# A change to a kernel

A Trainium2 kernel in raw Bass. Each change is traced through the code before it is run; then its result is given, and at the end why.

## The inputs

From the reference program:

~~~python
D_MODEL = 1024
BATCH = 1
SEQ = 256
DEPTH = 2
HEAD_DIM = 64
MIX_WIDTH = D_MODEL
N_HEADS_A = (MIX_WIDTH // 2) // (2 * HEAD_DIM)
DV_A = 2 * HEAD_DIM
N_HEADS_B = (MIX_WIDTH // 2) // HEAD_DIM
DILATED_PATTERNS = ((128, 1), (512, 4), (2048, 16))
N_HEADS_C = (MIX_WIDTH // 2) // HEAD_DIM
MOBA_BLOCK = 256
MOBA_TOPK = 3
MOBA_Q_CHUNK = 16
N_HEADS_D = (MIX_WIDTH // 2) // HEAD_DIM
FORGET_BIAS_INIT = 4.0
Q_BLOCK = 128
NUM_BUCKETS = 32
MAX_DISTANCE = 128
N_BIAS_HEADS = max(N_HEADS_A + N_HEADS_B, N_HEADS_C)
D_FF = -(-8 * D_MODEL // (3 * 256)) * 256
LN_EPS = 1e-5
DEEPNORM_ALPHA = (2 * DEPTH) ** 0.25
DEEPNORM_BETA = (8 * DEPTH) ** -0.25
ATTN_SCALE = HEAD_DIM ** -0.5
AB_SIZES = [N_HEADS_A * 2 * HEAD_DIM, N_HEADS_A * 2 * HEAD_DIM, N_HEADS_A * DV_A,
            N_HEADS_B * HEAD_DIM, N_HEADS_B * HEAD_DIM, N_HEADS_B * HEAD_DIM]
CD_SIZES = [N_HEADS_C * HEAD_DIM] * 3 + [N_HEADS_D * HEAD_DIM] * 3 + [N_HEADS_D]
IN_AB = sum(AB_SIZES)
NA_KH = 8
def setup_inputs(seed=0):
    out = dict(first_inputs(seed))
    for name, value in second_inputs(seed + 1).items():
        if name != "x":
            out[name + "_2"] = value
    return out
def setup_inputs(seed=0):
    import zlib
    import numpy as np
    out = dict(_drawn_inputs(seed))
    spreads = {}
    factors = {'b_ada': 3.955,
     'diff_subln_g': 8.0,
     'forget_b': 32.056,
     'b_ada_2': 2.797,
     'norm_g_2': 8.0,
     'qk_norm_g_2': 8.0,
     'na_rpb_2': 8.0,
     'wa_sink_2': 8.0}
    for name, (base, spread) in spreads.items():
        noise = np.random.default_rng([zlib.crc32(name.encode()), seed]).standard_normal(out[name].shape)
        drawn = base * np.exp(spread * noise) if base else spread * noise
        out[name] = jnp.asarray(drawn.astype(out[name].dtype))
    for name, factor in factors.items():
        out[name] = (out[name] * factor).astype(out[name].dtype)
    return out
~~~

## The kernel

This version passes the check below. Parts that the changes do not touch are left out, as marked.

~~~python
from contextlib import ExitStack
import numpy as np
import concourse.bass as bass
from concourse import mybir
F32 = mybir.dt.float32
F32R = mybir.dt.float32r
ALU = mybir.AluOpType
ACT = mybir.ActivationFunctionType
AX = mybir.AxisListType
P = 128
D = 1024
NT = D // P
T = 256
# ... lines 14 to 16 left out
HD = 64
# ... lines 18 to 24 left out
SCALE = HD ** -0.5
LAMBDA_INIT = 0.8 - 0.6
NA_H = 8
RPB_H, RPB_W = 15, 31
NEG = -1e30
BIAS_L = 384
# ... lines 31 to 34 left out
NA_ROWS, NA_WIDTH = 7, 128
NA_LINE = 2 * NA_H * NA_ROWS * NA_WIDTH
T5_COPIES = 16
def shape_constants():
# ... lines 39 to 42 left out
    half = np.arange(P) // HD
# ... lines 44 to 87 left out
    def __init__(self, sem, credit=0):
        self.sem, self.total, self.credit = sem, credit, credit
    def take(self, n):
        at = self.total
# ... lines 92 to 104 left out
def each(eng, lo, hi, unroll, body, chain=None, links=0):
    for s in range(lo, hi):
        body(At(None, s, 1, 1))
class Chain:
    def __init__(self, eng, sem):
        self.eng, self.sem, self.k, self.reg, self.per = eng, sem, 0, None, 0
# ... lines 111 to 119 left out
    def wait(self, k):
        self.eng.wait_ge(self.sem, self.reg * self.per + k if self.reg is not None else k)
    def link(self, ins):
        self.wait(self.mark(ins))
class Chunk:
    def __init__(self, n, kind, weight, k0, kt, c0, cw, order):
        self.n, self.kind, self.weight = n, kind, weight
# ... lines 127 to 131 left out
class Stage:
    def __init__(self, kind, *, ada=None, bias=None, bias_in=None, chunks=None, diff=None,
                 first=None, gain=None, gain_b=None, gate=None, groups=None, h_wait=None, half=None, hidden=None,
                 hi=None, host=None, items=None, koff=None, ktile=None, last_ln=None, layer=None, hosted=None,
                 mm=None, n=None, name=None, nblk=None, need=None, normed=None, o_wait=None, out=None, pairs=None,
                 q_in=None, qoff=None, qtile=None, ready=None, rmm=None, ro=None, root=None, rows=None, sums=None, scale=None,
                 shift=None, silu=None, sink=None, sq=None, steps=None, take=None, unroll=None, vblk=None,
                 vcol=None, vrow=None, vw=None, what=None, x=None, x_out=None, a32=None, halves=None, sub=None):
        self.kind, self.ada, self.bias, self.bias_in = kind, ada, bias, bias_in
        self.chunks, self.diff, self.first, self.gain, self.gain_b = chunks, diff, first, gain, gain_b
        self.gate, self.groups, self.h_wait, self.half, self.hidden = gate, groups, h_wait, half, hidden
        self.hi, self.host, self.items, self.koff, self.ktile = hi, host, items, koff, ktile
        self.last_ln, self.layer, self.hosted, self.mm, self.n = last_ln, layer, hosted, mm, n
        self.name, self.nblk, self.need, self.normed, self.o_wait, self.out = name, nblk, need, normed, o_wait, out
        self.pairs, self.q_in, self.qoff, self.qtile, self.ready = pairs, q_in, qoff, qtile, ready
        self.rmm, self.ro, self.root, self.rows, self.sums, self.scale = rmm, ro, root, rows, sums, scale
# ... lines 148 to 159 left out
        self.chunks, self.host, self.grp = chunks, host, grp
# ... lines 161 to 174 left out
def _build(nc, ctx, a, c, out):
    def sem(name):
        return ctx.enter_context(nc.semaphore(name))
    def sb(name, shape, dt=F32):
        return ctx.enter_context(nc.sbuf_tensor(name, shape, dt))
    X = sb("X", [P, NT, 2 * T])
# ... lines 181 to 188 left out
    ident = sb("ident", [P, P])
    ones = sb("ones", [P, P])
    head_sum = sb("head_sum", [P, 32])
    rotate = sb("rotate", [P, P])
    SILU_C = sb("silu_c", [P, 24])
    C_COLS = sb("c_cols", [P, 24])
# ... lines 195 to 197 left out
    E_COLS = sb("head_gain_cols", [P, 9])
# ... lines 199 to 202 left out
    SINK = sb("sink", [P, 16])
# ... lines 204 to 207 left out
    NSINK = sb("neg_sink", [P, 16])
    MX = sb("min_part", [P, 4])
    NM = sb("neg_max", [P, 4])
# ... lines 211 to 216 left out
    def region(name, shape, dt=F32, at=None):
        size = 4 * int(np.prod(shape[1:]))
        if at is None:
            at = used["at"]
            used["at"] = at + (size + 31) // 32 * 32
        return nc.alloc_sbuf_tensor_at(name, shape, dt, offset=at)
    AH = region("hidden_hi", [P, NF, 2 * T], F32R)
    AL = region("hidden_lo", [P, NF, 2 * T], F32R)
    used["at"] = base
    QB = region("q", [P, 8, 2 * T])
    KB = region("k", [P, 8, 2 * T])
    VB = region("v", [P, 4 * 640])
    PR = region("probs", [P, 4, 512])
    PT = region("probs_turned", [P, 4, 4, P])
    BT = region("bias", [P, 4096])
    o_at = used["at"]
    OF = region("o_diff", [P, 4, T])
    COS = region("cos", [P, T], at=o_at)
    SIN = region("sin", [P, T], at=o_at + 4 * T)
    dup = [region(f"dup{k}", [P, P], at=o_at + 8 * T + 4 * P * k) for k in range(2)]
    CAUSAL = region("causal", [P, T])
    NEIGH = region("neighbour", [P, T])
    WINDOW = region("window", [P, 2, T])
# ... lines 240 to 246 stand in the diff
    T5MASK = region("t5_mask", [N_T5, BIAS_L])
    T5ROW = region("t5_rows", [N_T5, BIAS_L])
    RPB = region("rpb_rows", [NA_H, 2, NA_ROWS, NA_WIDTH])
    LROW = region("lambda_rows", [P, 4, HD])
    LPROD = region("lambda_prod", [P, 2, HD])
    FRAW = region("forget_raw", [P, KC, 8])
    assert used["at"] <= nc.sbuf_usable_end
    OUTR = XIN
# ... lines 255 to 264 left out
    BANK = [ctx.enter_context(nc.psum_tensor(f"bank{b}", [P, 512], F32)) for b in range(8)]
    PAIR = [(BANK[0], BANK[1]), (BANK[2], BANK[3])]
    B_T, B_STAT, B_ADA = (BANK[4], BANK[5]), BANK[6], BANK[7]
    B_O = (BANK[6], BANK[7])
    t5_dram = nc.dram_tensor("t5_skew", (T5_COPIES, N_T5, BIAS_L), F32, kind="Internal").ap()
    na_lines = nc.dram_tensor("na_lines", (2 * NA_H, NA_ROWS * NA_WIDTH), F32, kind="Internal").ap()
    na_dram = nc.dram_tensor("na_skew", (64, NA_LINE), F32, kind="Internal").ap()
    landed = [sem(f"chunk_landed{i}") for i in range(RAW)]
    hi_done = sem("hi_done")
    lo_done = (sem("lo_done_even"), sem("lo_done_odd"))
    piece_used = Tally(sem("piece_used"), SPLIT)
    ada_used, ada_sum, ada_out = sem("ada_used"), sem("ada_sum"), sem("ada_out")
# ... lines 277 to 283 stand in the diff
    lam_sum, lam_exp = sem("lambda_sums"), sem("lambda_exp")
    h_ready = Tally(sem("h_ready"), 2)
    mod_src, mod_hi, mod_t2 = Tally(sem("mod_src")), Tally(sem("mod_hi")), Tally(sem("mod_t2"), 2)
    centred = Tally(sem("centred"))
    stat_in, stat_mm = Tally(sem("stat_in")), Tally(sem("stat_mm"), 2)
# ... lines 289 to 307 left out
    credited = [piece_used, ev_act, ev_dve, h_ready, mod_t2, act32, stat_mm, act_ready,
                 exp_done, copied, o_done, qn_read]
    CHUNKS, PIECES, GROUPS, ADA = [], [], [], []
    W = {"ada": [a["w_ada"][0], a["w_ada"][1], a["w_ada_2"][0], a["w_ada_2"][1]]}
# ... lines 312 to 314 left out
    def chunk(kind, w, k0, kt, c0, cw=CW, order=None):
        ch = Chunk(len(CHUNKS), kind, w, k0, kt, c0, cw, order)
# ... lines 317 to 334 left out
        m, at = ch.order
# ... lines 336 to 338 left out
        ch = chunk("a", view(W["ada"][m]), AK * (k % AG), AK, AW * (k // AG), AW, order=(m, k // AG))
# ... lines 340 to 346 left out
    ROUNDS = ((8, 9, 12), (10, 11, 4, 5), (6, 7, 0, 1), (2, 3))
# ... lines 348 to 363 left out
        kind = it.what[0]
# ... lines 365 to 371 left out
    def ada_run(n):
        add("ada", chunks=[ada_chunk() for _ in range(n)], hosted=len(ADA))
    def need(ada, last):
        n = sum(ADA_CHUNKS[:ada]) + D // CW * (last + 1)
        assert n <= len(ADA), (n, len(ADA))
        return n // AG
    def mod(kind, ada, shift, scale, n, gain=None, gain_b=None, last_ln=False):
        s = add(kind, ada=ada, shift=shift, scale=scale, n=n, gain=gain, gain_b=gain_b, last_ln=last_ln,
                need=None if last_ln else need(ada, max(shift, scale)))
        if kind != "mod":
# ... lines 382 to 388 left out
        if not last_ln:
            s.src = mod_src.take(8) if kind != "mod" else None
            s.hi, s.t2, s.h = (t.take(8) for t in (mod_hi, mod_t2, h_ready))
    def ffn(w_in, w_out, n, ada, gate, half, hosted, first):
        steps, host = [], hosted
        for s in range(NF // 2):
            g = chunk("g", view(w_in), 0, KC, CW * s)
            a1 = ada_chunk() if host and len(ADA) < sum(ADA_CHUNKS) else None
            u = chunk("g", view(w_in), 0, KC, DFF + CW * s)
            steps.append(Step(g=g, u=u, host=a1, gg=group("act"), ug=group("dve")))
        done = len(ADA) if steps[-1].host is None and host else None
# ... lines 400 to 402 left out
        for m in range(4):
            cs = [chunk("g", view(w_out), k, min(KC, NF - k), CW * m) for k in range(0, NF, KC)]
            groups.append(Rows(chunks=cs, host=ada_chunk() if steps[-1].host and m < 3 else None,
                               grp=group("dve")))
        add("proj", n=n, groups=groups, ada=ada, gate=gate, half=half, hidden=True, first=first,
            ready=act_ready.total, x_out=x_ready.take(1),
            need=need(ada, gate))
# ... lines 410 to 416 stand in the diff
    def qkv(w, items, n, hosted, q_n, layer):
        st = add("qkv", n=n, items=[], ready=h_ready.total, first=n == T, layer=layer)
        for c0, what in items:
# ... lines 420 to 426 left out
        st.done = ev_act.total
        if layer >= 2:
            st.sq, st.sums, st.root, st.rstd = qn_sq.take(13), qn_sums.take(13), qn_root.take(4), qn_rstd.take(4)
            st.rows = {t: q_n if t < 8 else n for t in range(13)}
# ... lines 431 to 436 left out
        st.hosted = len(ADA)
        state.update(q_in=st.done, normed=None, hosted=st.hosted)
    def heads(qtile, ktile, vcol, out, bias, sink=None, diff=False, nblk=lambda qt: 4, qoff=0, koff=0, vblk=0,
              vrow=640, vw=P):
        return [Half(n=0, p=p, qt=qt, nb=nblk(qt), q=qtile(p), k=ktile(p), qoff=qoff, koff=koff, vblk=vblk,
                     vcol=vcol(p), vw=vw, vrow=vrow, bias=bias and (lambda hh, p=p, qt=qt: bias(p, hh, qt)),
                     sink=None if sink is None else sink(p), diff=diff, out=out(p))
                for p in range(4) for qt in range(2)]
    def attention(halves, sub=None):
        s = add("attn", halves=halves, sub=sub, **state)
        s.bias_in = bias_in.total
        for n, h in enumerate(halves):
# ... lines 449 to 451 left out
            h.sk = sink_done.take(2) if h.sink is not None else None
# ... lines 453 to 456 left out
        for n, h in enumerate(halves):
# ... lines 458 to 460 left out
        at = 0
# ... lines 462 to 464 left out
    def causal_heads(q, k, vcol, out_tile, bias, diff=False):
        return heads(lambda p: q + p, lambda p: k + p, lambda p: vcol + P * p, lambda p: out_tile + p, bias,
                     diff=diff, nblk=lambda qt: qt + 1, vrow=D)
# ... lines 468 to 472 left out
    add("setup")
    ada_run(8)
    mod("mod", 0, 0, 1, T)
# ... lines 476 to 482 stand in the diff
    w_out(a["w_o"][0], T, 0, 2, True, 4)
    mod("ln", 0, 3, 4, T, gain=0, gain_b=32)
    ffn(a["w_ffn_in"][0], a["w_ffn_out"][0], T, 0, 5, False, True, True)
    mod("ln", 1, 0, 1, T, gain=8, gain_b=40)
# ... lines 487 to 493 stand in the diff
    FORGET = PLAN[-1].halves[8:]
    w_out(a["w_o"][1], T, 1, 2, True, 3)
    mod("ln", 1, 3, 4, T, gain=16, gain_b=48)
    ffn(a["w_ffn_in"][1], a["w_ffn_out"][1], T, 1, 5, False, True, True)
    mod("ln", 1, 0, 0, T, gain=24, gain_b=56, last_ln=True)
    for l in range(DEPTH):
        last = l == DEPTH - 1
        n = 2 * T
        mod("rms", 2 + l, 0, 1, n, gain=64 + 24 * l)
        ffn(a["w_ffn_up_2"][l, 0], a["w_ffn_down_2"][l, 0], n, 2 + l, 2, True, True, False)
        mod("rms", 2 + l, 3, 4, n, gain=64 + 24 * l + 8)
# ... lines 505 to 521 left out
        mod("rms", 2 + l, 6, 7, n2, gain=64 + 24 * l + 16)
        ffn(a["w_ffn_up_2"][l, 1], a["w_ffn_down_2"][l, 1], n2, 2 + l, 8, True, True, False)
    add("finish")
    assert len(ADA) == sum(ADA_CHUNKS), len(ADA)
# ... lines 526 to 533 left out
        ch = p.chunk
# ... lines 535 to 547 left out
    def wait_slot(eng, at, f):
        if f(at.u).n < RAW:
            return
        before = lambda s: CHUNKS[f(s).n - RAW]
        if before(at.u).kind == "g":
            wait_split(eng, at, lambda s: before(s).pieces[-2])
            if at.reg is not None:
                eng.sem_inc(sp_waited, 1)
# ... lines 556 to 558 left out
        if at.reg is not None:
            eng.sem_inc(sp_waited, 1)
# ... lines 561 to 563 left out
    def wait_apart(eng, on, value, count):
        eng.wait_ge(on, value)
        eng.sem_inc(count, 1)
    block = ctx.enter_context(nc.Block())
    @block.sync
    def _(sp):
        def load(at, f):
            ch = f(at.u)
            wait_slot(sp, at, f)
            src = ch.weight[:, ch.k0:ch.k0 + ch.kt, bass.ds(at(lambda s: f(s).c0), ch.cw)]
            sp.dma_start(raw_ap(ch.n, ch.kt, ch.cw), src).then_inc(landed[ch.n % RAW], 16)
# ... lines 575 to 586 left out
        def bias(s, part, parts):
# ... lines 588 to 593 left out
            if s.what == "t5":
                h0, n = s.rows
                tiles = [(CAUSAL[:, :], c["neg_causal"])]
                for r in range(0, P, T5_COPIES):
                    src = bass.AP(t5_dram.tensor, h0 * BIAS_L + P - 1 - r,
                                  [[N_T5 * BIAS_L - 1, T5_COPIES], [BIAS_L, n], [1, T]])
                    tiles.append((BT[r:r + T5_COPIES, 0:n * T].rearrange("p (h k) -> p h k", h=n), src))
            else:
                tiles, row = [], NA_ROWS * NA_WIDTH
                for q in range(4):
                    half, qt = q % 2, q // 2
                    for h in range(NA_H):
                        src = bass.AP(na_dram.tensor, (s.layer * NA_H + h) * row + (3 - q) * NA_WIDTH + 63,
                                      [[NA_LINE - 1, 64], [NA_WIDTH, 4], [1, 64]])
                        dst = BT[64 * half:64 * half + 64, 512 * h + T * qt:512 * h + T * qt + T]
                        tiles.append((dst.rearrange("p (i k) -> p i k", i=4), src))
                if part == 0:
                    for dst, src in ((SPREAD, c["head_spread"]), (COS[:, :], c["cos"]), (SIN[:, :], c["sin"]),
                                     (dup[0][:, :], c["dup0"]), (dup[1][:, :], c["dup1"])):
                        sp.dma_start(dst, src).then_inc(spread_in, 16)
                tiles += [(NEIGH[:, :], c["neg_neighbour"]), (WINDOW[:, :, :].rearrange("p q k -> p (q k)"), c["neg_window"])]
            for dst, src in tiles[len(tiles) * part // parts:len(tiles) * (part + 1) // parts]:
                sp.dma_start(dst, src).then_inc(bias_in.sem, 16)
        for s, after in zip(PLAN, PLAN[1:] + [None]):
# ... lines 618 to 641 left out
    def _(pool):
        chain = Chain(pool, pool_chain)
        def const(dst, src):
            pool.dma_start(dst, src).then_inc(const_in, 16)
        def setup():
            for t in credited:
                pool.sem_inc(t.sem, t.credit)
# ... lines 649 to 663 left out
            for l in range(2):
                src = RPB[:, l, :, :].rearrange("h i w -> h (i w)")
                pool.dma_start(na_lines[l * NA_H:(l + 1) * NA_H, :], src).then_inc(skew_out, 16)
            pool.dma_start(FRAW[:, :, :], view(a["w_in_cd"][0])[:, :, 3 * D:3 * D + 8]).then_inc(fg_in, 16)
# ... lines 668 to 689 left out
        for s in PLAN:
            if s.kind == "setup":
                setup()
            elif s.kind in ("mod", "ln", "rms") and not s.last_ln:
# ... lines 694 to 698 left out
                    pool.dma_start(sel, c["neg_select"].rearrange("h (a p) -> h a p", a=8)).then_inc(fg_sel, 16)
                pool.wait_ge(fg_cum, 2)
                pool.dma_start(CUMS[1], CUMS[0]).then_inc(fg_sel, 16)
# ... lines 702 to 707 stand in the diff
    def _(pe):
        closed, one = {"at": 0}, At(None, 0, 1, 1)
        def mm(o, w, x, start, stop):
# ... lines 711 to 715 left out
        def ada(at, f):
# ... lines 717 to 721 left out
        def sum_rows(g):
            nv = vectors(ADA[AG * g])
# ... lines 724 to 726 left out
            for j in range(AW // P):
                for v in range(nv):
                    ins = mm(B_ADA[:, j * nv + v:j * nv + v + 1],
                             ACC[:, g % 2, v, j * P:(j + 1) * P], ones[:, 0:1], True, True)
# ... lines 731 to 736 left out
        def features(at, f, grp, kt_all, k_base, xh, xl, n, width=2, left=None, ready=None, hook=None):
            ch = f(at.u)
            for i, pc in enumerate(ch.pieces):
# ... lines 740 to 766 left out
        def modulated(last):
            return lambda kk: pe.wait_ge(h_ready.sem, last - NT + kk + 1)
        def qk_norm(s, i, j):
            for what in QK_AT.get((i, j), ()):
# ... lines 771 to 779 left out
                elif kind in ("spread", "rope", "dup"):
                    pe.wait_ge(qn_read.sem, s.take[what] - 1)
                    o = B_T[s.take[what] % 2]
                    if kind == "spread":
# ... lines 784 to 786 left out
                        rows = slice(32 * k, 32 * k + 32)
# ... lines 788 to 795 left out
        def qkv(s):
            for i, it in enumerate(s.items):
# ... lines 798 to 817 left out
                if it.host:
                    ada(one, lambda _: it.host)
            if s.hosted:
                close(s.hosted)
        def ffn_in(s):
            def step(at, ready=None):
                wait_bank(at, lambda k: s.steps[k].gg)
                features(at, lambda k: s.steps[k].g, s.steps[at.u].gg, KC, 0, HH, HL, s.n, ready=ready)
                if s.steps[at.u].host:
                    ada(at, lambda k: s.steps[k].host)
# ... lines 828 to 833 left out
        def proj(s, norm):
            xh, xl, kt = (AH, AL, NF) if s.hidden else (HH, HL, NT)
# ... lines 836 to 840 left out
            def two(at):
                for b in range(2):
                    grp = lambda k: s.groups[2 * k + b]
                    wait_bank(at, lambda k: grp(k).grp)
                    for j in range(len(grp(0).chunks)):
                        features(at, lambda k: grp(k).chunks[j], grp(at.u).grp, kt, KC * j, xh, xl, s.n,
                                 ready=hidden if s.hidden and at.u == 0 and b == 0 else None)
                    if grp(at.u).host:
                        ada(at, lambda k: grp(k).host)
                    if b or at.u:
                        sums(norm, 2 * at.u + b - 1, s.groups[2 * at.u + b - 1].grp.done)
            for k in range(2):
                two(At(None, k, 1, 1))
# ... lines 854 to 860 stand in the diff
                ins = pe.transpose(BANK[0][:, at:at + n], r[:, :], ident[0:n, 0:n])
                at += n
# ... lines 863 to 878 stand in the diff
                    if done:
                        pe.wait_ge(ev_dve.sem, done)
                    ins = mm(B_STAT[:, 0:s.n], ones[:, :], X[:, t, 0:s.n], t == 0, t == NT - 1)
                    if t == NT - 1:
# ... lines 883 to 885 left out
        def squares(s, t, bank):
            pe.wait_ge(stat_in.sem, s.stat_in + t + 1)
            mm(bank[:, 0:s.n], ones[:, :], T1[:, t % 2, 0:s.n], t == 0, t == NT - 1).then_inc(stat_mm.sem, 1)
        def busy(n):
            for _ in range(n):
                mm(B_T[1][:, 0:P], ident[:, :], ones[:, :], True, True)
        def stats(s, before):
# ... lines 893 to 895 left out
                sums(s, m)
            if s.kind == "ln":
                busy(4)
# ... lines 899 to 904 stand in the diff
                nk, at = P * h.nb, h.qoff + P * h.qt
                forget = h in FORGET
                if h is FORGET[0]:
# ... lines 908 to 910 left out
                o = [BANK[2 * (h.n % 2) + hh] for hh in range(2)]
                for hh in range(2):
                    half = slice(HD * hh, HD * hh + HD)
                    ins = mm(o[hh][:, 0:nk], QB[half, h.q, at:at + P], KB[half, h.k, h.koff:h.koff + nk], True,
# ... lines 915 to 927 left out
            def turn(h):
                for k in range(h.slots):
# ... lines 930 to 932 left out
                    for hh in range(h.units) if h.slots == 1 else (k,):
                        pe.wait_ge(probs.sem, h.pb + hh + 1)
                        for b in range(h.nb):
                            ins = pe.transpose(bank[:, col:col + P], PR[:, 2 * (h.n % 2) + hh, P * b:P * b + P],
                                               ident[:, :])
# ... lines 938 to 953 left out
            def sub_sums():
                for j in range(2):
                    pe.wait_ge(sub_sq, j + 1)
                    pe.wait_ge(copied.sem, s.sub_cp + j - 1)
                    mm(B_T[(s.sub_cp + j) % 2][:, :], ones[:, :], T1[:, j, :], True, True).then_inc(sub_mm, 1)
            pe.wait_ge(ev_act.sem, s.q_in)
# ... lines 960 to 981 left out
        for before, s, after in zip([None] + PLAN, PLAN, PLAN[1:] + [None]):
            if s.kind == "setup":
                setup()
            elif s.kind == "ada":
                for ch in s.chunks:
                    ada(one, lambda _, ch=ch: ch)
# ... lines 988 to 1001 left out
    def _(act):
        chain = Chain(act, act_chain)
        late = list(range(SPLIT))
        one = At(None, 0, 1, 1)
        def split(at, f):
# ... lines 1007 to 1010 left out
            act.activation(WH[:, p.g % SPLIT, 0:p.kt * CW].rearrange("p (t n) -> p t n", n=CW),
                           raw_ap(ch.n, ch.kt, CW)[:, p.k0:p.k0 + p.kt, :], ACT.Copy).then_inc(hi_done, 1)
        def flush():
            while late:
                g = late.pop(0)
                split(one, lambda _: PIECES[g])
        def used(at, f):
            act.wait_ge(piece_used.sem, at(lambda s: f(s).g + SPLIT + 1))
# ... lines 1019 to 1030 stand in the diff
            rows(ROWS[3][32:64, :], a["ln_b"].rearrange("l j (t p) -> (l j t) p", p=P))
            rows(ROWS[3][64:112, :], a["norm_g_2"].rearrange("l j (t p) -> (l j t) p", p=P))
# ... lines 1033 to 1055 stand in the diff
        def squares(s, m, done):
            if s.kind == "rms":
                act.wait_ge(ev_dve.sem, done)
                for t in (2 * m, 2 * m + 1):
                    square(s, t)
        def stats(s, before):
            act.wait_ge(x_ready.sem, s.x)
            for t in range(6 if s.kind == "rms" and before.kind == "proj" else 0, NT):
# ... lines 1064 to 1066 left out
            act.wait_ge(stat_mm.sem, s.stat + NT)
            bank, eps = (B_T[0], EPS[:, 0:1]) if s.kind == "ln" else (B_STAT, EPS[:, 1:2])
            act.activation(RB[:, 0:s.n], bank[:, 0:s.n], ACT.Sqrt, bias=eps, scale=1.0 / D).then_inc(rstd_sq.sem, 1)
        def modulate(s):
            act.wait_ge(ada_out, s.need)
            ad = AD[s.ada]
            def tile(at):
                par, t = at.u % 2, at(lambda k: k)
                if s.kind != "mod":
                    act.wait_ge(mod_src.sem, at(lambda k: s.src + k + 1))
                wait_apart(act, h_ready.sem, at(lambda k: s.h + k - 1), act_waited)
                for v in range(s.n // T):
                    cols = slice(v * T, v * T + T)
                    src = T1[:, par, cols] if s.kind == "rms" else \
                        X[:, bass.ds(t, 1), cols].rearrange("p o n -> p (o n)")
                    sc = GS[:, bass.ds(t, 1), v] if s.kind == "rms" else ad[:, bass.ds(at(lambda k: 8 * s.scale + k), 1), v]
                    sh = ad[:, bass.ds(at(lambda k: 8 * s.shift + k), 1), v]
                    ins = act.activation(T2[:, par, cols], src, ACT.Identity, bias=sh, scale=sc)
                ins.then_inc(mod_t2.sem, 1)
            each(act, 0, 8, 2, tile)
        def qk_squares(s, it):
            pair = PAIR[it.grp.n % 2]
            for j, t in enumerate(item_tiles(it)):
                (r, k), w = place(t), s.rows[t]
# ... lines 1091 to 1093 left out
        def qk_roots(s, i, j):
            for kind, r in QK_AT.get((i, j), ()):
                if kind == "sums":
                    rows = slice(0, 32 * len(ROUNDS[r]))
# ... lines 1098 to 1102 left out
        def qkv(s):
            if s.layer == 0:
                act.wait_ge(skew_out, 48)
            for i, it in enumerate(s.items):
# ... lines 1107 to 1115 left out
                if kind in "qk":
                    dst, t = (QB if kind == "q" else KB), it.what[1]
# ... lines 1118 to 1133 left out
                ins.then_inc(ev_act.sem, 1)
        def ffn_in(s):
            n = s.n
            def hidden_hi(at):
                t = at(lambda k: 2 * k)
                wait_apart(act, act32.sem, at(lambda k: s.a32 + k + 1), act_waited)
                act.activation(AH[:, bass.ds(t, 2), 0:n], T2[:, :, 0:n], ACT.Copy).then_inc(act_hi.sem, 1)
            def step(at):
# ... lines 1142 to 1147 left out
                act.activation(T1[:, 1, 0:n], PAIR[gg.n % 2][1][:, 0:n], ACT.Silu).then_inc(silu_g.sem, 1)
                act.wait_ge(silu_g.sem, at(lambda k: s.silu + k + 1))
                act.sem_inc(ev_act.sem, 1)
# ... lines 1151 to 1168 left out
        def attn(s):
# ... lines 1170 to 1186 left out
            def copy(h):
                for k in range(h.slots):
# ... lines 1189 to 1195 left out
                    act.activation(PT[:, slot % 4, 0:nb, :], bank[:, 0:P * nb].rearrange("p (b n) -> p b n", n=P),
                                   ACT.Copy).then_inc(copied.sem, 1)
# ... lines 1198 to 1202 left out
            def sub_roots():
# ... lines 1204 to 1209 left out
                act.sem_inc(sub_rt, 1)
            exp(hs[0])
            for i, h in enumerate(hs):
# ... lines 1213 to 1219 left out
        for before, s, after in zip([None] + PLAN, PLAN, PLAN[1:] + [None]):
            if s.kind == "setup":
                setup()
            elif s.kind == "ada":
                flush()
            elif s.kind in ("mod", "ln", "rms"):
                if s.kind != "mod":
# ... lines 1227 to 1232 stand in the diff
                ffn_in(s)
            elif s.kind == "proj":
                proj(s, after)
            elif s.kind == "attn":
                attn(s)
            elif s.kind == "finish":
                for b in (0, 2):
                    act.wait_ge(out_mm, b + 1)
                    act.activation(OUTR[:, b // 2, 0:512], BANK[b][:, :], ACT.Copy).then_inc(out_cp, 1)
    @block.vector
    def _(dve):
        chain = Chain(dve, dve_chain)
# ... lines 1245 to 1249 left out
        def flush():
            while late:
                g = late.pop(0)
                split(one, lambda _: PIECES[g])
        def used(at, f):
            dve.wait_ge(piece_used.sem, at(lambda s: f(s).g + SPLIT + 1))
        def ada(at, f, part=0, parts=1):
# ... lines 1257 to 1265 left out
            for k in range(AK * part // parts, AK * (part + 1) // parts):
                for v in range(nv):
                    acc = ACC[:, g % 2, v, :]
                    i = first + k if ch.order[0] < 2 else 8 + 2 * (first + k) + v
                    if first + k == 0:
                        ins = dve.tensor_scalar(acc, w[:, k, :], SILU_C[:, i:i + 1], None, ALU.mult)
                    else:
                        chain.wait(closed["acc"][v])
                        ins = dve.scalar_tensor_tensor(out=acc, in0=w[:, k, :], scalar=SILU_C[:, i:i + 1], in1=acc,
                                                       op0=ALU.mult, op1=ALU.add)
                    closed["acc"][v] = chain.mark(ins)
            if part == parts - 1:
                chain.wait(closed["acc"][nv - 1])
                dve.sem_inc(ada_used, 1)
        def ahead_of(at, f, host=None, hook=None):
            n = len(f(at.u).pieces)
            for i in range(n):
                ahead(at, lambda k: f(k).pieces[i], split, late)
                if host:
                    ada(at, host, i, n)
# ... lines 1286 to 1291 left out
        def columns(g):
            m, at = ADA[AG * g].order
            nv, n = vectors(ADA[AG * g]), AW // P
# ... lines 1295 to 1297 left out
            if nv == 2:
                b = b[:, :, None].broadcast_to([P, n, 2])
                o, i = AD[m][:, n * at:n * at + n, :], B_ADA[:, 0:2 * n].rearrange("p (c v) -> p c v", v=2)
            else:
                o, i = AD[m][:, n * at:n * at + n, 0], B_ADA[:, 0:n]
            dve.tensor_tensor(o, i, b, ALU.add).then_inc(ada_out, 1)
        def setup():
            dve.memset(ZERO[:, :], 0.0)
# ... lines 1306 to 1332 stand in the diff
            chain.link(dve.tensor_tensor(LPROD[:, :, :], pairs[:, :, 0, :], pairs[:, :, 1, :], ALU.mult))
            dve.tensor_reduce(LAM[:, 0:2], LPROD[:, :, :], AX.X, ALU.add).then_inc(lam_sum, 1)
            dve.wait_ge(lam_exp, 1)
            ins = dve.scalar_tensor_tensor(out=LAM[:, 4:5], in0=LAM[:, 3:4], scalar=LAMBDA_INIT, in1=LAM[:, 2:3],
                                           op0=ALU.subtract, op1=ALU.subtract)
            chain.link(ins)
            dve.wait_ge(fg_hi, 1)
# ... lines 1340 to 1346 stand in the diff
            n, ad = s.n, AD[s.ada]
            rms = s.kind == "rms"
            if rms:
                nv = n // T
                g = G_COLS[:, s.gain:s.gain + 8][:, :, None].broadcast_to([P, 8, nv])
                chain.link(dve.tensor_tensor(GS[:, :, 0:nv], ad[:, 8 * s.scale:8 * s.scale + 8, 0:nv], g, ALU.mult))
            if s.kind == "ln":
                dve.wait_ge(mean_mm.sem, s.mean + 1)
                for t in range(NT):
                    dve.scalar_tensor_tensor(out=X[:, t, 0:n], in0=B_STAT[:, 0:n], scalar=-1.0 / D, in1=X[:, t, 0:n],
                                             op0=ALU.mult, op1=ALU.add).then_inc(centred.sem, 1)
                dve.wait_ge(centred.sem, s.cen + NT)
            if s.kind != "mod":
                dve.wait_ge(rstd_sq.sem, s.rstd + 1)
                chain.link(dve.reciprocal(RB[:, 0:n], RB[:, 0:n]))
            linked = s.kind == "ln"
            def tile(at):
                par, t = at.u % 2, at(lambda k: k)
                x = flat(X[:, bass.ds(t, 1), 0:n])
                if s.kind != "mod":
                    if not s.last_ln:
                        dve.wait_ge(mod_t2.sem, at(lambda k: s.t2 + k - 1))
                    ins = dve.tensor_tensor(T1[:, par, 0:n], x, RB[:, 0:n], ALU.mult)
                    if rms:
                        ins.then_inc(mod_src.sem, 1)
                    else:
                        chain.link(ins)
                        ins = dve.tensor_scalar(x, T1[:, par, 0:n],
                                                G_COLS[:, bass.ds(at(lambda k: s.gain + k), 1)],
                                                G_COLS[:, bass.ds(at(lambda k: s.gain_b + k), 1)], ALU.mult, ALU.add)
                        if s.last_ln:
                            return
                        ins.then_inc(mod_src.sem, 1)
                    dve.wait_ge(mod_src.sem, at(lambda k: s.src + k + 1))
                for v in range(n // T):
                    cols = slice(v * T, v * T + T)
                    src = T1[:, par, cols] if rms else flat(X[:, bass.ds(t, 1), cols])
# ... lines 1384 to 1390 left out
        def ffn_in(s):
            n = s.n
            def step(at):
# ... lines 1394 to 1403 left out
                dve.sem_inc(ev_dve.sem, 1)
# ... lines 1405 to 1407 left out
        def proj(s):
            n, ad = s.n, AD[s.ada]
            dve.wait_ge(ada_out, s.need)
            for m, g in enumerate(s.groups):
# ... lines 1412 to 1434 left out
                dve.sem_inc(g.grp.tally.sem, 1)
            dve.sem_inc(x_ready.sem, 1)
# ... lines 1437 to 1448 left out
        def forget_cum():
# ... lines 1450 to 1455 left out
            chain.link(dve.drain())
# ... lines 1457 to 1460 left out
            dve.tensor_scalar(NCUM[0], CUM[0], -1.0, None, ALU.mult).then_inc(fg_cum, 1)
        def qk_norm(s, i, j):
            for what in QK_AT.get((i, j), ()):
                kind, t = what
                if kind == "recip":
                    rows = slice(0, 32 * len(ROUNDS[t]))
                    dve.wait_ge(qn_root.sem, s.root + t + 1)
                    dve.reciprocal(RB[rows, :], RB[rows, :]).then_inc(qn_rstd.sem, 1)
# ... lines 1469 to 1490 left out
        def attn(s):
            dve.wait_ge(bias_in.sem, s.bias_in)
            hs = s.halves
            def maxima(h):
# ... lines 1495 to 1497 left out
                for hh in range(2) if free else ():
                    j = first + hh
                    dve.wait_ge(scores.sem, h.u + hh + 1)
                    o, src = (MX if h.bias else NM)[:, j:j + 1], BANK[j][:, free]
# ... lines 1502 to 1511 left out
                for hh in range(2) if h.bias else ():
                    j, w = first + hh, min(nk, T)
                    if free:
                        chain.wait(marks[hh])
# ... lines 1516 to 1520 left out
            def row_scale(h):
# ... lines 1522 to 1528 left out
                if h.diff:
                    p1 = PR[:, first + 1, 0:nk]
                    dve.tensor_scalar(p1, p1, RI[:, first + 1:first + 2], LAM[:, 4:5], ALU.mult, ALU.mult
                                      ).then_inc(second.sem, 1)
                else:
                    for hh in range(2):
                        p0 = PR[:, first + hh, 0:nk]
                        dve.tensor_scalar(p0, p0, RI[:, first + hh:first + hh + 1], None, ALU.mult
                                          ).then_inc(probs.sem, 1)
            def join(h):
                first, nk = 2 * (h.n % 2), P * h.nb
                dve.wait_ge(second.sem, h.second + 1)
                dve.scalar_tensor_tensor(out=PR[:, first, 0:nk], in0=PR[:, first, 0:nk], scalar=RI[:, first:first + 1],
                                         in1=PR[:, first + 1, 0:nk], op0=ALU.mult, op1=ALU.add).then_inc(probs.sem, 1)
            def take(h, pair):
# ... lines 1544 to 1547 left out
                else:
                    hi, lo = HH[:, h.out, h.qoff:h.qoff + T], HL[:, h.out, h.qoff:h.qoff + T]
                    chain.link(dve.tensor_copy(hi, o))
# ... lines 1551 to 1553 left out
            for i, h in enumerate(hs):
# ... lines 1555 to 1563 left out
            take(hs[-1], (len(hs) - 1) // 2)
        for s in PLAN:
            if s.kind == "setup":
                setup()
# ... lines 1568 to 1581 stand in the diff
                        forget_cum()
                        continue
                    ahead_of(one, lambda _: it.chunk, (lambda _: it.host) if it.host else None,
                             (lambda j: qk_norm(s, i, j)) if s.layer >= 2 else None)
# ... lines 1586 to 1593 left out
            elif s.kind == "finish":
                for b in (1, 3):
                    dve.wait_ge(out_mm, b + 1)
                    dve.tensor_copy(OUTR[:, b // 2, 512:1024], BANK[b][:, :]).then_inc(out_cp, 1)
_INS = ["x", "c", "rel_bias", "w_ada", "b_ada", "ln_g", "ln_b", "w_in_ab", "diff_lambda", "diff_subln_g",
        "w_in_cd", "forget_b", "w_o", "w_ffn_in", "w_ffn_out", "c_2", "ctx_2", "c_ctx_2", "w_ada_2", "b_ada_2",
        "norm_g_2", "w_ffn_up_2", "w_ffn_down_2", "w_in_2", "w_out_2", "qk_norm_g_2", "na_rpb_2", "wa_sink_2"]
def kernel(**inputs):
# ... lines 1602 to 1613 left out
    out = nc.dram_tensor("out_0_dram", (1, T, D), F32, kind="ExternalOutput").ap()
# ... lines 1615 to 1617 left out
~~~

## The check

Each version is built for the chip and then run in the instruction-level simulator with its race detector on. The run must end, and the outputs must be finite and agree with the reference within bounds. A version can fail by a data race, a semaphore race, a deadlock, NaN or inf, wrong values, a read of memory that it has not written, or a refusal by the build. The simulator fills memory that was never written with NaN and refuses most reads of bytes that still belong to an earlier tile.

## Change 1, to the kernel above

~~~diff
--- before.py
+++ after.py
@@ -240,7 +240,6 @@
     assert used["at"] <= nc.sbuf_usable_end and base + 2 * NF * 2 * T * 4 <= nc.sbuf_usable_end
     used["at"] = base
     XIN = region("x_rows", [P, 2, D])
-    CIN = region("ctx_rows", [P, 2, D])
     ROWS = [region(f"rows{k}", [n, P]) for k, n in enumerate((120, 72, 72, 112, 9))]
     ONEHOT = region("onehot", [32, BIAS_L])
     TABLE = region("table", [32, N_T5])
@@ -277,7 +276,8 @@
     ev_act, ev_dve = Tally(sem("evac_act"), 2), Tally(sem("evac_dve"), 2)
     const_in, rows_in, setup_mm = sem("const_in"), sem("rows_in"), sem("setup_mm")
     tokens_in = sem("tokens_in")
-    TURN_BANKS = (3, 4, 5, 6, 1, 0, 3, 4)
+    cond_in, ctx_in, ctx_mm, ctx_done = sem("cond_in"), sem("ctx_in"), sem("ctx_turned"), sem("ctx_done")
+    TURN_BANKS = (3, 4, 5, 6)
     setup_act, t5_rows, region_free = sem("x_turned"), sem("t5_rows_ready"), sem("lambda_done")
     skew_out, skew_src, na_out = sem("skew_out"), sem("skew_src"), sem("na_out")
     silu_done, cols_done = sem("silu_done"), sem("cols_done")
@@ -410,7 +410,7 @@
     def w_out(w, n, ada, gate, first, hosted):
         groups = [Rows(chunks=[chunk("g", view(w), 0, KC, CW * m)], host=ada_chunk() if m < hosted else None,
                        grp=group("dve")) for m in range(4)]
-        all_hosted = len(ADA) if ada == 3 else None
+        all_hosted = len(ADA) if ada in (0, 3) else None
         add("proj", hosted=all_hosted, n=n, groups=groups, ada=ada, gate=gate, half=False, hidden=False, first=first,
             ready=o_done.total, x_out=x_ready.take(1),
             need=need(ada, gate))
@@ -476,7 +476,7 @@
     qkv(a["w_in_ab"][0],
         [(0, ("q", 0)), (256, ("q", 2)), (512, ("k", 0)), (768, ("k", 2)), (1024, ("v", 0)), (1280, ("v", 256)),
          (1536, ("q", 4)), (1792, ("q", 6)), (2048, ("k", 4)), (2304, ("k", 6)), (2560, ("v", 512)),
-         (2816, ("v", 768))], T, 10, T, 0)
+         (2816, ("v", 768))], T, 8, T, 0)
     add("bias", what="t5", rows=(0, 12), take=bias_in.take(16 * 9))
     attention(causal_heads(0, 0, 0, 0, t5(lambda p, hh: p), diff=True)
               + causal_heads(4, 4, 512, 4, t5(lambda p, hh: 4 + 2 * p + hh)), sub=(10, 11, 12))
@@ -487,7 +487,7 @@
     qkv(a["w_in_cd"][0],
         [(0, ("q", 0)), (256, ("q", 2)), (3072, ("forget",)), (512, ("k", 0)), (768, ("k", 2)), (1024, ("v", 0)),
          (1280, ("v", 256)), (1536, ("q", 4)), (1792, ("q", 6)), (2048, ("k", 4)), (2304, ("k", 6)),
-         (2560, ("v", 512)), (2816, ("v", 768))], T, 8, T, 1)
+         (2560, ("v", 512)), (2816, ("v", 768))], T, 10, T, 1)
     add("bias", what="t5", rows=(12, 8), take=bias_in.take(16 * 9))
     attention(causal_heads(0, 0, 0, 0, t5(lambda p, hh: 2 * p + hh))
               + causal_heads(4, 4, 512, 4, lambda p, hh, qt: CAUSAL[:, T - P * (qt + 1):T]))
@@ -702,6 +702,11 @@
             elif s.kind == "attn":
                 if s.sub:
                     pool.wait_ge(skew_out, 48)
+                    pool.wait_ge(ev_act.sem, s.q_in)
+                    for q in range(2):
+                        pool.dma_start(X[:, 4 * q:4 * q + 4, T:2 * T],
+                                       a["ctx_2"][0, P * q:P * q + P, :].rearrange("p (t n) -> p t n", t=4)
+                                       ).then_inc(ctx_in, 16)
                     pool.dma_start(na_dram, na_lines.rearrange("h w -> (h w)").rearrange("(o n) -> o n", o=1)
                                    .broadcast_to([64, NA_LINE])).then_inc(na_out, 16)
     @block.tensor
@@ -854,7 +859,9 @@
             if s.hosted:
                 close(s.hosted)
         def setup():
-            pe.wait_ge(rows_in, 16 * 14)
+            pe.wait_ge(cond_in, 16 * 4)
+            pe.transpose(B_ADA[:, 0:24], ROWS[0][0:24, :], ident[0:24, 0:24]).then_inc(setup_mm, 1)
+            pe.wait_ge(rows_in, 16 * 10)
             at = 0
             for r in ROWS:
                 n = r.shape[0]
@@ -863,16 +870,20 @@
             ins.then_inc(setup_mm, 1)
             pe.wait_ge(const_in, 16 * 9)
             mm(BANK[2][0:N_T5, 0:BIAS_L], TABLE[:, :], ONEHOT[:, :], True, True).then_inc(setup_mm, 1)
-            pe.wait_ge(tokens_in, 32)
-            for i, b in enumerate(TURN_BANKS):
-                src, k = (XIN, CIN)[i // 4], i % 4
-                if i >= 4:
-                    pe.wait_ge(setup_act, i - 3)
+            pe.wait_ge(tokens_in, 16)
+            for k, b in enumerate(TURN_BANKS):
                 for t in range(2):
                     for q in range(2):
                         ins = pe.transpose(BANK[b][:, T * t + P * q:T * t + P * q + P],
-                                           src[:, q, P * (2 * k + t):P * (2 * k + t + 1)], ident[:, :])
+                                           XIN[:, q, P * (2 * k + t):P * (2 * k + t + 1)], ident[:, :])
                 ins.then_inc(setup_mm, 1)
+        def context():
+            pe.wait_ge(ctx_in, 32)
+            for f in range(NT):
+                for q in range(2):
+                    ins = pe.transpose(BANK[f // 2][:, T * (f % 2) + P * q:T * (f % 2) + P * q + P],
+                                       X[:, 4 * q + f // 2, T + P * (f % 2):T + P * (f % 2) + P], ident[:, :])
+            ins.then_inc(ctx_mm, 1)
         def sums(s, m, done=None):
             for t in (2 * m, 2 * m + 1):
                 if s.kind == "ln":
@@ -899,6 +910,8 @@
                 for t in range(NT):
                     squares(s, t, B_T[0])
                     busy(1)
+            if s.last_ln:
+                context()
             busy(22 if s.kind == "rms" else 12)
         def attn(s):
             def score(h):
@@ -1019,12 +1032,19 @@
         def rows(dst, src):
             act.dma_start(dst, src).then_inc(rows_in, 16)
         def setup():
-            rows(ROWS[0][0:8, :], a["c"].rearrange("a (t p) -> (a t) p", p=P))
-            rows(ROWS[0][8:16, :], a["c_2"].rearrange("a (t p) -> (a t) p", p=P))
-            rows(ROWS[0][16:24, :], a["c_ctx_2"].rearrange("(t p) -> t p", p=P))
+            cond = [(ROWS[0][0:8, :], a["c"].rearrange("a (t p) -> (a t) p", p=P)),
+                    (ROWS[0][8:16, :], a["c_2"].rearrange("a (t p) -> (a t) p", p=P)),
+                    (ROWS[0][16:24, :], a["c_ctx_2"].rearrange("(t p) -> t p", p=P)), (ident[:, :], c["ident"])]
+            for dst, src in cond:
+                act.dma_start(dst, src).then_inc(cond_in, 16)
+            rows(ones[:, :], c["ones"])
             rows(ROWS[0][24:120, :], a["b_ada"].rearrange("l (t p) -> (l t) p", p=P))
-            rows(ident[:, :], c["ident"])
-            rows(ones[:, :], c["ones"])
+            act.wait_ge(cols_done, 1)
+            act.activation(SILU_C[:, 0:8], C_COLS[:, 0:8], ACT.Silu)
+            pairs = SILU_C[:, 8:24].rearrange("p (t v) -> p t v", v=2)
+            for v in range(2):
+                ins = act.activation(pairs[:, :, v], C_COLS[:, 8 + 8 * v:16 + 8 * v], ACT.Silu)
+            ins.then_inc(silu_done, 1)
             for l in range(2):
                 rows(ROWS[1 + l][:, :], a["b_ada_2"][l].rearrange("(t p) -> t p", p=P))
             rows(ROWS[3][0:32, :], a["ln_g"].rearrange("l j (t p) -> (l j t) p", p=P))
@@ -1033,23 +1053,21 @@
             rows(ROWS[4][0:1, :], a["diff_subln_g"])
             for hf in range(2):
                 rows(ROWS[4][1:9, hf * HD:(hf + 1) * HD], a["qk_norm_g_2"].rearrange("l j d -> (l j) d"))
-            for dst, src in ((XIN, a["x"]), (CIN, a["ctx_2"])):
-                act.dma_start(dst[:, :, :], src.rearrange("a (q p) d -> p (a q) d", p=P)).then_inc(tokens_in, 16)
-            act.wait_ge(cols_done, 1)
-            act.activation(SILU_C[:, 0:8], C_COLS[:, 0:8], ACT.Silu)
-            pairs = SILU_C[:, 8:24].rearrange("p (t v) -> p t v", v=2)
-            for v in range(2):
-                ins = act.activation(pairs[:, :, v], C_COLS[:, 8 + 8 * v:16 + 8 * v], ACT.Silu)
-            ins.then_inc(silu_done, 1)
-            for i, b in enumerate(TURN_BANKS):
-                act.wait_ge(setup_mm, 3 + i)
-                half = (i // 4) * T
-                act.activation(X[:, 2 * (i % 4):2 * (i % 4) + 2, half:half + T],
-                               BANK[b][:, :].rearrange("p (t n) -> p t n", t=2), ACT.Copy).then_inc(setup_act, 1)
+            act.dma_start(XIN[:, :, :], a["x"].rearrange("a (q p) d -> p (a q) d", p=P)).then_inc(tokens_in, 16)
+            for k, b in enumerate(TURN_BANKS):
+                act.wait_ge(setup_mm, 4 + k)
+                act.activation(X[:, 2 * k:2 * k + 2, 0:T], BANK[b][:, :].rearrange("p (t n) -> p t n", t=2),
+                               ACT.Copy).then_inc(setup_act, 1)
+        def lambdas():
             act.wait_ge(lam_sum, 1)
             act.activation(LAM[:, 2:4], LAM[:, 0:2], ACT.Exp).then_inc(lam_exp, 1)
             act.wait_ge(fg_in, 16)
             act.activation(FH[:, :, :], FRAW[:, :, :], ACT.Copy).then_inc(fg_hi, 1)
+        def context():
+            act.wait_ge(ctx_mm, 1)
+            for b in range(4):
+                act.activation(X[:, 2 * b:2 * b + 2, T:2 * T], BANK[b][:, :].rearrange("p (t n) -> p t n", t=2),
+                               ACT.Copy)
         def square(s, t):
             act.wait_ge(stat_mm.sem, s.stat + t - 1)
             act.activation(T1[:, t % 2, 0:s.n], X[:, t, 0:s.n], ACT.Square).then_inc(stat_in.sem, 1)
@@ -1227,6 +1245,10 @@
                     stats(s, before)
                 if not s.last_ln:
                     modulate(s)
+                else:
+                    context()
+                if s.kind == "mod":
+                    lambdas()
             elif s.kind == "qkv":
                 qkv(s)
             elif s.kind == "ffn_in":
@@ -1306,27 +1328,26 @@
             dve.memset(EPS[:, 0:1], LN_EPS)
             dve.memset(EPS[:, 1:2], NORM_EPS)
             dve.wait_ge(setup_mm, 1)
-            at = 0
+            dve.tensor_copy(C_COLS[:, :], B_ADA[:, 0:24]).then_inc(cols_done, 1)
+            dve.wait_ge(silu_done, 1)
+        def parameters():
+            dve.wait_ge(setup_mm, 2)
             b0 = BANK[0]
-            dve.tensor_copy(C_COLS[:, :], b0[:, 0:24])
             dve.tensor_copy(B1[:, :, :], b0[:, 24:120].rearrange("p (l n) -> p l n", l=2))
             dve.tensor_copy(B2[:, :, :], b0[:, 120:264].rearrange("p (l n) -> p l n", l=2))
             dve.tensor_copy(G_COLS[:, :], b0[:, 264:376])
             chain.link(dve.tensor_copy(E_COLS[:, :], b0[:, 376:385]))
-            dve.sem_inc(cols_done, 1)
             for j in (1, 2, 4, 5):
                 dve.tensor_scalar(B1[:, :, 8 * j:8 * j + 8], B1[:, :, 8 * j:8 * j + 8], 1.0, None, ALU.add)
             for j in (1, 4, 7):
                 dve.tensor_scalar(B2[:, :, 8 * j:8 * j + 8], B2[:, :, 8 * j:8 * j + 8], 1.0, None, ALU.add)
             dve.tensor_scalar(E_COLS[:, 0:1], E_COLS[:, 0:1], 1.0 - LAMBDA_INIT, None, ALU.mult)
             for k in (1, 3, 5, 7):
-                ins = dve.tensor_scalar(E_COLS[:, k:k + 1], E_COLS[:, k:k + 1], -SCALE, None, ALU.mult)
+                dve.tensor_scalar(E_COLS[:, k:k + 1], E_COLS[:, k:k + 1], -SCALE, None, ALU.mult)
             dve.wait_ge(const_in, 16 * 9)
-            ins = dve.tensor_scalar(NSINK[:, :], SINK[:, :], -1.0, None, ALU.mult)
-            chain.link(ins)
-            dve.wait_ge(silu_done, 1)
+            chain.link(dve.tensor_scalar(NSINK[:, :], SINK[:, :], -1.0, None, ALU.mult))
         def lambdas():
-            dve.wait_ge(setup_mm, 2)
+            dve.wait_ge(setup_mm, 3)
             dve.scalar_tensor_tensor(out=T5ROW[:, :], in0=BANK[2][0:N_T5, 0:BIAS_L], scalar=-1.0, in1=T5MASK[:, :],
                                      op0=ALU.mult, op1=ALU.add).then_inc(t5_rows, 1)
             pairs = LROW[:, :, :].rearrange("p (a b) d -> p a b d", b=2)
@@ -1340,7 +1361,6 @@
             dve.tensor_tensor(FL[:, :, :], FRAW[:, :, :], FH[:, :, :].bitcast(F32), ALU.subtract).then_inc(fg_lo, 1)
             dve.wait_ge(fg_lo, 1)
             dve.sem_inc(region_free, 1)
-            dve.wait_ge(setup_act, 8)
         def flat(ap):
             return ap.rearrange("p o n -> p (o n)")
         def norm(s):
@@ -1568,14 +1588,17 @@
             elif s.kind == "ada":
                 for ch in s.chunks:
                     ada(one, lambda _, ch=ch: ch)
-                    if ch is s.chunks[3]:
-                        lambdas()
+                    if ch is s.chunks[1]:
+                        parameters()
+                flush()
                 close(s.hosted)
-                flush()
+                dve.wait_ge(setup_act, 4)
             elif s.kind in ("mod", "ln", "rms"):
                 if s.need:
                     dve.wait_ge(ada_out, s.need)
                 norm(s)
+                if s.kind == "mod":
+                    lambdas()
             elif s.kind == "qkv":
                 for i, it in enumerate(s.items):
                     if it.what[0] == "forget":
~~~

### Trace

1. Hunks, in order.
 - `CIN` is removed, so later setup regions move down 8192 bytes.
 - Semaphores `cond_in, ctx_in, ctx_mm, ctx_done` are added; `TURN_BANKS` becomes (3, 4, 5, 6).
 - `w_out` gains a close for ada 0; qkv hosting goes from 10 and 8 to 8 and 10.
 - Pool loads ctx into the right half of `X` at the first attention.
 - PE setup gains an early transpose into `B_ADA`, and `context()` runs in the last_ln stats.
 - ACT setup is reordered; `lambdas` and `context` become separate functions.
 - DVE setup is split into setup, `parameters` and `lambdas`; flush moves before close; `lambdas` runs after the mod stage.

2. Counts. `cond_in` gets four DMAs and is waited at 64. `rows_in` gets ones, b_ada, two b_ada_2, ln_g, ln_b, norm_g_2, subln and two qk_norm: ten, waited at 160. `tokens_in` gets one DMA, waited at 16. `setup_mm` is 1 for cond, 2 for rows, 3 for T5 and 4..7 for tokens. ACT waits `4 + k`, `parameters` 2 and `lambdas` 3. All agree. `ctx_done` is never used.

3. Can early setup stall? ACT waits `cols_done` before issuing the rest of its rows. `cols_done` needs only PE's first transpose, which needs `cond_in`; that count includes ident. No cycle. `B_ADA` is overwritten later by `sum_rows`, which needs DVE's accumulations, issued after DVE's wait on `silu_done`; ACT's Silu follows `cols_done`. Ordered.

4. Are B1 and B2 ready for `columns`? `parameters` runs after chunk 1, before close. The lag of `columns` inside `ada` stands in omitted lines. The division by `AG` in `need` suggests groups of several chunks, so group 0 is consumed afterwards. Nothing printed contradicts this.

5. Ada totals, with `D // CW` taken as 4. 8 + 8 + 4 = 20 chunks; `mod("ln", 0, 3, 4)` needs 4·5 = 20, and close(20) is now requested. The ffn adds 11 + 3, giving 34; the next ln needs 24 + 8 = 32, leaving two spare chunks, the same margin as the former 22 against 20 without a close. Layer 1 then reaches 43 either way, so the final assert is unaffected.

6. Regions. From `base`: XIN to 8192, ROWS to 10752, ONEHOT to 12288, TABLE (20 columns) to 12384, T5MASK to 13920, T5ROW to 15456, RPB to 22624, LROW to 23648, LPROD to 24160, FRAW to 24416. QB covers 0..16384 and KB 16384..32768. Does ACT's first QB/KB write race DVE's FRAW read? FRAW lies in KB tile 3 at byte 1632, beyond columns 0:T (1024 bytes), so layer 0 does not write it. LROW does overlap, but ACT waited on `lam_sum`. RPB and T5ROW are DMA sources covered by `act.wait_ge(skew_out, 48)`. Clean.

7. `lambdas` now reads `BANK[2]` after the mod stage. May PE already be writing that bank in qkv group 1? `wait_bank` does not wait at all for the first two groups. One thing that holds PE back is the split of chunk 1's pieces. DVE flushed only `SPLIT` pieces beforehand; later splits come after `lambdas`. If a chunk has at least `SPLIT` pieces, the read is ordered before the write; otherwise the split does not order them. Both numbers are in omitted lines, so this stays open. No deadlock appears: DVE waits on `lam_exp` only after finishing its h tiles and issuing the instructions that increment `t5_rows` and `lam_sum`.

8. ACT's own left-half `X`: setup writes it and modulate reads it. For t = 0 and 1 the `h_ready` credit passes. `ada_out` reaches its need in close, which precedes `dve.wait_ge(setup_act, 4)`. Is the read then unordered? DVE's flush, now before close, waits on ACT's splits, whose `hi_done` increments come from ACT instructions issued after the X copies; the Trainium skill gives ScalarE a strict FIFO queue. So the path X copy, `hi_done`, columns, `ada_out`, modulate exists. Closed by the moved `flush()`, assuming the omitted split lines wait on `hi_done`.

9. Context load. Pool writes `X[:, 4q:4q+4, T:2T]`, untouched by stages with n = T. Token row element d = 256t + n; PE reads tile `4q + f // 2` at offset `128·(f % 2)`, which is feature 128f: f=0 is tile 0 offset 0, f=3 tile 1 offset 128, f=7 tile 3 offset 128. Output goes to bank f//2 at 256·(f%2) + 128q, matching ACT's copy to tiles 2b, 2b+1. Values are right.

10. Are banks 0..3 free for PE's context? Before it PE waits `stat_in` for all eight squares, which follow DVE's centring and so the last projection's evacuation. Free. ACT overwrites the staged ctx only after `ctx_mm`, set by the last transpose. Ordered.

11. Who reads the new right half first? ACT's copies carry no increment: `act.activation(X[:, 2 * b:2 * b + 2, T:2 * T], ...)` ends with plain `ACT.Copy`. The next stage is rms with n = 2T, whose `before` is ln, so ACT squares start at t = 0 and read `X[:, 0, 0:512]`, tile 0 of copy b = 0. Waits between: `x_ready` ≥ s.x, a DVE event of the last_ln norm that depends on ACT only through the earlier Sqrt; and `stat_mm` ≥ s.stat − 1, met by the previous stage's squares. For t = 1 the value is s.stat, likewise old. For t = 2 it is s.stat + 1, needing the matmul of this stage's square 0, hence after the copies.

12. So squares 0 and 1 read bytes that ACT itself wrote with no completion wait between. The Trainium skill says of VectorE that an in-order pipeline does not make a same-engine read-after-write safe, and reports stale reads of a ScalarE accumulator output as well. With intervening instructions it reports the staleness gone on VectorE, so values may survive; the accesses remain unordered by any semaphore. The kernel itself synchronises such pairs elsewhere, with `chain.link` and `dve.wait_ge(centred.sem, ...)`, and ACT has its own `act_chain`. Omitted lines 1064 to 1066 could hold a wait, but the diff does not alter them.

13. Weighing. Counts, addresses and values hold. The main fault is the unsynchronised copy-then-square on ACT, present on every schedule; the `BANK[2]` read is a possible second of the same kind. Expected: the race detector reports the right half of X at the first rms stage. The uncertainty is whether same-engine pairs on ACT are counted.

Verdict before the run: it fails with a data race (chance of passing: 46 in 100).

### Result

The version failed with a data race.

~~~text
RaceCondition: Single-core race (core 0)
READ(X) without proper synchronization with prior op WRITE(X) which is Activation instruction #698, but this READ is only synchronized with Activation instructions through #697.
Prior Instruction I-20405 : ACT Activation wait:S[ctx_turned]>=1 out=[dt.float32@X_set+256:[[4096, 128], [512, 2], [1, 256]]] in=[dt.float32@bank0_set:[[512, 128], [1, 512]], 0, 1, 0] func=ActivationFunctionType.Copy 
Current Instruction I-20411 : ACT Activation wait:S[stat_mm]>=33 out=[dt.float32@tmp1_set:[[1024, 128], [1, 512]]] in=[dt.float32@X_set:[[4096, 128], [1, 512]], 0, 1, 0] func=ActivationFunctionType.Square  update:S[stat_in]++1
~~~

## Trying a fix

Steps 11 and 12 found it. Prior I-20405, Activation #698, is copy `b = 0` into `X` from `bank0`; current I-20411 is the `Square` of tile 0, whose `stat_mm >= 33` is an old count. ACT itself must wait for its four copies, with the unused `ctx_done`.

~~~diff
--- before.py
+++ after.py
@@ -1068,5 +1068,6 @@
             for b in range(4):
                 act.activation(X[:, 2 * b:2 * b + 2, T:2 * T], BANK[b][:, :].rearrange("p (t n) -> p t n", t=2),
-                               ACT.Copy)
+                               ACT.Copy).then_inc(ctx_done, 1)
+            act.wait_ge(ctx_done, 4)
         def square(s, t):
             act.wait_ge(stat_mm.sem, s.stat + t - 1)
~~~

All four copies increment `ctx_done`, and ACT passes `>= 4` before any square, so both early squares are ordered; DVE's later reads of `X` follow through `stat_mm` and `rstd_sq`. The semaphore has no other user and the copies need only `ctx_mm`, so no deadlock arises. The message lies past setup and layer 1. The remaining risk is a later fault that the run never reached. Chance of passing: 90 in 100.

The patched version passed the check.

The pass confirms the cause: with the four copies counted and awaited, the check reports nothing more. The patch cures the fault and keeps the whole change. The patched version was not run on a chip. Waiting for all four is slightly more than square 0 needs, since it reads only tile 0 of copy 0.

## Why change 1 failed

The deciding rule comes from the message: for the check, program order alone does not order a read after a write of the same bytes by an earlier instruction of the same engine. Before the read there must be a wait that cannot pass until that write has completed, or an explicit drain.

Before the change the right half of `X` was filled in setup by copies that each incremented `setup_act`, and `dve.wait_ge(setup_act, 8)` stood at the end of DVE's `lambdas`, before DVE's later stages. The change moved the copies and dropped that increment.

Harm on a chip is not settled. The Trainium skill's VectorE page measures stale same-engine reads on VectorE and for a ScalarE accumulator output, but says that one intervening VectorE op removes the former. Here three more copies stand between the pair, and no run tried that case on a chip.

The trace in hindsight. The forecast was right. Step 11 decided it: it found the copies without an increment and showed that the waits for squares 0 and 1 are already met. Step 12 supplied the rule, and step 2 had noted that `ctx_done` is never used.

Step 1 misdescribes one hunk: DVE's `lambdas` already stood apart from `setup` before the change, and only `parameters` is split off.

Steps 4, 7 and 8 rested on omitted lines, and so did what step 11 says of `x_ready`; the message settles the latter, since no wait before the read covered Activation #698. The `BANK[2]` doubt of step 7, named again in step 13 as a possible second fault, is also in the patched version, whose check reported nothing; so the checker finds it ordered, though the printed lines do not show by what. The same pass settles steps 4 and 8 for the simulator.

To carry over. When a change adds or moves a write, look for a wait before the first read that cannot pass until that write has completed, also when both run on the same engine. A wait that counts and credits from earlier stages already meet does not serve. A semaphore declared for the hand-over but never incremented or waited on can mark the place to look.
